# A change to a kernel

A Trainium2 kernel in raw Bass. Each change is traced through the code before it is run; then its result is given, and at the end why.

## The inputs

From the reference program:

~~~python
D_MODEL = 1024
BATCH = 1
SEQ = 512
DEPTH = 2
CTX_LEN = 256
GRID_W = 64
Q_BLOCK = 128
RET_CHUNK = 128
ROPE_BASE = 10000.0
NORM_EPS = 1e-6
N_MOD = 6
RET_HEADS = 4
RET_DK = 128
RET_DV = 256
RET_DECAY_START = 5.0
RET_BWD_OFFSET = 0.5
MLA_HEADS = 8
MLA_Q_RANK = 256
MLA_KV_RANK = 256
MLA_NOPE = 64
MLA_ROPE = 32
MLA_V = 128
GQA_HEADS = 8
GQA_KV_HEADS = 2
GQA_HD = 128
FFN_HIDDEN = ((8 * D_MODEL + 3 * 256 - 1) // (3 * 256)) * 256
RET_W = RET_HEADS * RET_DV
MLA_W = MLA_HEADS * MLA_V
GQA_W = GQA_HEADS * GQA_HD
N_BRANCH = 3
IN_SIZES = (
    RET_HEADS * RET_DK,
    RET_HEADS * RET_DK,
    RET_W,
    RET_W,
    MLA_Q_RANK,
    MLA_KV_RANK,
    MLA_ROPE,
    GQA_W,
    GQA_KV_HEADS * GQA_HD,
    GQA_KV_HEADS * GQA_HD,
    N_BRANCH * D_MODEL,
)
IN_DIM = sum(IN_SIZES)
kernel_name = 'hybrid_ret_mla_gqa_dit_trunk'
_drawn_inputs = setup_inputs
def setup_inputs(seed: int = 0) -> dict:
    key = jax.random.key(seed)
    ks = jax.random.split(key, 22)
    f32 = jnp.float32
    D = D_MODEL
    def normal(k, shape, s=1.0):
        return jax.random.normal(k, shape, f32) * s
    def dense(k, shape, fan_in, gain=1.0):
        return jax.random.normal(k, shape, f32) * (gain * fan_in ** -0.5)
    def norm_gain(k, shape):
        return 1.0 + 0.02 * jax.random.normal(k, shape, f32)
    return {
        'x': normal(ks[0], (BATCH, SEQ, D)),
        'c': normal(ks[1], (BATCH, D)),
        'ctx': normal(ks[2], (BATCH, CTX_LEN, D)),
        'c_ctx': normal(ks[3], (D,)),
        'w_mod': dense(ks[4], (DEPTH, D, N_MOD * D), D, 0.5),
        'b_mod': normal(ks[5], (DEPTH, N_MOD * D), 0.02),
        'g_mix': norm_gain(ks[6], (DEPTH, D)),
        'w_in': dense(ks[7], (DEPTH, D, IN_DIM), D),
        'g_mla_q': norm_gain(ks[8], (DEPTH, MLA_Q_RANK)),
        'g_mla_kv': norm_gain(ks[9], (DEPTH, MLA_KV_RANK)),
        'w_mla_qb': dense(ks[10], (DEPTH, MLA_Q_RANK, MLA_HEADS * (MLA_NOPE + MLA_ROPE)), MLA_Q_RANK),
        'w_mla_kvb': dense(ks[11], (DEPTH, MLA_KV_RANK, MLA_HEADS * (MLA_NOPE + MLA_V)), MLA_KV_RANK),
        'g_gqa_q': norm_gain(ks[12], (DEPTH, GQA_HD)),
        'g_gqa_k': norm_gain(ks[13], (DEPTH, GQA_HD)),
        'w_ret_o': dense(ks[14], (DEPTH, RET_W, D), RET_W),
        'w_mla_o': dense(ks[15], (DEPTH, MLA_W, D), MLA_W),
        'w_gqa_o': dense(ks[16], (DEPTH, GQA_W, D), GQA_W),
        'w_out': dense(ks[17], (DEPTH, D, D), D),
        'g_ffn': norm_gain(ks[18], (DEPTH, D)),
        'w_ffn_in': dense(ks[19], (DEPTH, D, 2 * FFN_HIDDEN), D),
        'w_ffn_out': dense(ks[20], (DEPTH, FFN_HIDDEN, D), FFN_HIDDEN),
        'g_final': norm_gain(ks[21], (D,)),
    }
def setup_inputs(seed=0):
    import zlib
    import numpy as np
    out = dict(_drawn_inputs(seed))
    spreads = {}
    factors = {'g_mix': 8.0,
     'g_mla_q': 8.0,
     'g_mla_kv': 8.0,
     'w_mla_qb': 2.944,
     'g_gqa_q': 8.0,
     'g_gqa_k': 8.0,
     'g_ffn': 6.684,
     'g_final': 2.743}
    for name, (base, spread) in spreads.items():
        noise = np.random.default_rng([zlib.crc32(name.encode()), seed]).standard_normal(out[name].shape)
        drawn = base * np.exp(spread * noise) if base else spread * noise
        out[name] = jnp.asarray(drawn.astype(out[name].dtype))
    for name, factor in factors.items():
        out[name] = (out[name] * factor).astype(out[name].dtype)
    return out
~~~

## The kernel

This version passes the check below. Parts that the changes do not touch are left out, as marked.

~~~python
from contextlib import ExitStack
import numpy as np
import concourse.bass as bass
from concourse import mybir
F32 = mybir.dt.float32
F32R = mybir.dt.float32r
ALU = mybir.AluOpType
ACT = mybir.ActivationFunctionType
AX = mybir.AxisListType
P = 128
D = 1024
LAT = 512
CTX = 256
TOK = LAT + CTX
DEPTH = 2
KT = D // P
# ... lines 17 to 19 left out
RET_HEADS, RET_DK, RET_DV = 4, 128, 256
MLA_HEADS, MLA_RANK, MLA_NOPE, MLA_ROPE, MLA_V = 8, 256, 64, 32, 128
MLA_QK = MLA_NOPE + MLA_ROPE
RKT = MLA_RANK // P
GQA_HEADS, GQA_KV, GQA_HD = 8, 2, 128
FFN = 2816
FT = FFN // P
# ... lines 27 to 35 stand in the diff
NCONST = 4
O_RQ = 0
O_RK = O_RQ + RET_HEADS * RET_DK
O_RV = O_RK + RET_HEADS * RET_DK
O_RG = O_RV + RET_HEADS * RET_DV
# ... lines 41 to 45 left out
O_GV = O_GK + GQA_KV * GQA_HD
O_GATE = O_GV + GQA_KV * GQA_HD
G_LAYER = 2 * KT + 2 * RKT + 2
G_FINAL = DEPTH * G_LAYER
NGAIN = G_FINAL + KT
DEC1 = LAT + 3 * P
DEC2 = LAT + P
DEC = DEC1 + DEC2
def add(a, b, times=1):
    out = dict(a)
    for name, n in b.items():
        out[name] = out.get(name, 0) + n * times
# ... lines 58 to 64 stand in the diff
LAG = {"s_rinv": 1, "s_pn": 1, "t_ready": 2, "t_hi": 2, "t_lo": 2, "y_ready": 2, "y_hi": 2, "y_lo": 2}
def attention(nq, first=0, last=0):
    out = {name: nq for name in ("s_ready", "s_max", "s_nm", "s_exp")}
    for name, lag in LAG.items():
        out[name] = (nq // 2 if name[0] == "y" else nq) + lag * (last - first)
# ... lines 70 to 75 left out
def plan():
    phases, now = [], {"f_lo": 2, "y_lo": 1, "m_add": 1}
    def phase(kind, layer, turns, per, once=(), **args):
        nonlocal now
        once = dict(once)
        phases.append(dict(kind=kind, layer=layer, turns=turns, per=per, base=dict(now), once=once, **args))
        now = add(add(now, once), per, turns)
    for layer in range(DEPTH):
        full = layer < DEPTH - 1
        nt = TOK if full else LAT
        nq = nt // P
        units = 8 if full else 6
# ... lines 88 to 92 left out
        phase("mods", layer, 0, {}, {"mod": 1 + layer}, gains=range(1 + layer))
        summed = {"sq_used": 1, "n_std": 1, "n_rstd": 1, "n_diag": 1, "n_bc": 1}
        if layer:
            phase("summed", layer, 0, {}, summed, nt=TOK)
        phase("norm", layer, 0, {}, norm, nt=TOK, first=True)
        phase("mla_in", layer, 0, {}, total(
            {"chunk": 6, "free0": 3, "free1": 2, "v_stat": 2, "v_std": 2, "v_rstd": 2,
# ... lines 100 to 126 stand in the diff
        phase("out", layer, KT // 2, total({"chunk": 2, "free0": 1, "free1": 1}, sums, *[VECTOR] * (2 * nmod)),
              nt=nt, kt=KT, mod=2, nmod=nmod, j0=5 * KT, home=0, sums=True)
        if layer == 0:
            phase("mods", layer, 0, {}, {"mod": 1}, gains=(1,))
        phase("summed", layer, 0, {}, summed, nt=nt)
        phase("norm", layer, 0, {}, norm, nt=nt, first=False)
        for g, (t0, n) in enumerate(GROUPS):
            phase("ffn", layer, n // 2, {"chunk": 4, "free0": 2, "free1": 2, "f_hi": 2, "f_lo": 2},
                  nt=nt, paired=g == 0)
            nmod = 2 - 2 * layer
# ... lines 137 to 148 left out
    def __init__(self, ph, i=0, end=False):
# ... lines 150 to 152 left out
    def v(self, name, k=0):
        per = self.per.get(name, 0)
        at = self.base.get(name, 0) + k
        return at + self.i * per if per else at
# ... lines 157 to 160 left out
class Tiles:
    def __init__(self, at, ka, nq, first):
        self.at, self.ka, self.nq, self.first = at, ka, nq, first
    def v(self, name, m):
        n = self.nq // 2 if name[0] == "y" else self.nq
        return self.at.v(name, self.ka * n + m + 1 + (0 if self.first else LAG.get(name, 0)))
    def steps(self, last):
# ... lines 168 to 170 left out
    def prob(self, m):
# ... lines 172 to 184 left out
def build(nc, a):
    ctx = ExitStack()
    with ctx:
# ... lines 188 to 190 left out
        def sem(name):
            if name not in sems:
                sems[name] = ctx.enter_context(nc.semaphore(name))
            return sems[name]
        at = (nc.sbuf_base + 31) // 32 * 32
# ... lines 196 to 198 left out
        at = (nc.sbuf_base + 31) // 32 * 32
        early = nc.alloc_sbuf_tensor_at("early", [P, EARLY, CH], F32, offset=at)
        hh, hl = sb("hh", [P, KT, TOK], F32R), sb("hl", [P, KT, TOK], F32R)
        at = (nc.sbuf_base + 31) // 32 * 32
        yh, yl = sb("yh", [P, KT, TOK], F32R), sb("yl", [P, KT, TOK], F32R)
        side = nc.alloc_sbuf_tensor_at("side", [P, KT, TOK], F32, offset=at)
        raw = sb("raw", [P, 2, CH])
        wh, wl = sb("wh", [P, 2, CH], F32R), sb("wl", [P, 2, CH], F32R)
        kh, kl = sb("kh", [P, TOK], F32R), sb("kl", [P, TOK], F32R)
        qh, ql = sb("qh", [P, TOK], F32R), sb("ql", [P, TOK], F32R)
        q2h, q2l = sb("q2h", [P, TOK], F32R), sb("q2l", [P, TOK], F32R)
        vh, vl = sb("vh", [P, 2, TOK], F32R), sb("vl", [P, 2, TOK], F32R)
        tmp = sb("tmp", [P, 3, TOK])
        prob = sb("prob", [P, 4, TOK])
        pth, ptl = sb("pth", [P, 6, 2 * P], F32R), sb("ptl", [P, 6, 2 * P], F32R)
        rope = sb("rope", [P, 2, LAT])
        at = (nc.sbuf_base + 31) // 32 * 32
        fence = sb("fence", [P, DEC + 8])
        dec = nc.alloc_sbuf_tensor_at("dec", [P, DEC], F32, offset=at)
# ... lines 218 to 235 left out
        ps = ctx.enter_context(nc.psum_tensor("ps", [P, 8 * LAT], F32))
        BANK = LAT
        def home(kind, i, k=0):
# ... lines 239 to 244 left out
        def pair(slot):
            return ps[:, 2 * BANK * slot:2 * BANK * slot + TOK]
# ... lines 247 to 252 left out
        FOLD = (6 * BANK, 7 * BANK)
        vh_f = vh[:, :, :].rearrange("p a b -> p (a b)")
# ... lines 255 to 262 stand in the diff
        @block.sync
        def _(sp):
# ... lines 265 to 277 left out
        def _(act):
            def split(at, k):
                s = at.slot(k)
                act.wait_ge(sem(f"raw_in{s}"), at.half(k) * 16)
                used = at.v("chunk", k - 1)
                if not isinstance(used, int) or used > 0:
                    act.wait_ge(sem("product"), used)
                act.activation(wh[:, s, :], raw[:, s, :], ACT.Copy).then_inc(sem("w_hi"), 1)
            def plain(at, kc, slot, dst, rows=P, nt=TOK):
                act.wait_ge(sem("product"), at.v("chunk", kc + 1))
                act.activation(dst[0:rows, 0:nt], pair(slot)[0:rows, 0:nt], ACT.Copy).then_inc(sem("e_hi"), 1)
            def std(at, k, nt, n, rows=P):
                act.wait_ge(sem("v_stat"), at.v("v_stat", k + 1))
                act.activation(tmp[0:rows, 2, 0:nt], pair(AUX)[0:rows, 0:nt], ACT.Sqrt, bias=eps[0:rows, :],
                               scale=1.0 / n).then_inc(sem("v_std"), 1)
            def roped(at, kc, kv, kf, slot, dst, rows, r0, nt, scale=1.0, before=lambda: None):
                act.wait_ge(sem("product"), at.v("chunk", kc + 1))
                act.wait_ge(sem("v_lo"), at.v("v_lo", kv))
                act.activation(tmp[0:rows, 0, 0:nt], pair(slot)[0:rows, 0:nt], ACT.Copy,
                               scale=scale).then_inc(sem(f"free{slot}"), 1)
                before()
                act.wait_ge(sem("v_full"), at.v("v_full", kf + 1))
                act.activation(dst[r0:rows, 0:nt], tmp[r0:rows, 0, 0:nt], ACT.Copy).then_inc(sem("v_hi"), 1)
# ... lines 301 to 305 left out
            def attend(at, ka, nt, scale, home, fill=lambda n: None, first=False, last=False):
                c = Tiles(at, ka, nt // P, first)
                for n in range(c.steps(last)):
                    if n < c.nq:
# ... lines 310 to 315 left out
                        act.activation(prob[:, c.prob(n), 0:w], ps[:, s0:s0 + w], ACT.Exp, bias=nm[:, n:n + 1],
                                       scale=scale(n), accum_out=rs[:, n:n + 1]).then_inc(sem("s_exp"), 1)
# ... lines 318 to 321 left out
                    if c.has(m):
                        st = c.span(m)
                        act.wait_ge(sem("t_ready"), c.v("t_ready", m))
                        act.activation(pth[:, 0:st, (m % 2) * P:(m % 2) * P + P],
                                       ps[:, TRANS:TRANS + st * P].rearrange("p (s q) -> p s q", q=P),
                                       ACT.Copy).then_inc(sem("t_hi"), 1)
            def y_hi(c, b, home):
                col = 2 * P * (b % (c.nq // 2))
# ... lines 330 to 348 stand in the diff
                q, pieces, k, v = mla_steps(nt // P, raws)
                ck = c0 + 1 + raws
                def fill(n):
                    if query and n == q:
                        split(at, c0 + 1)
                        act.wait_ge(sem("product"), at.v("chunk", c0 + 1))
                        act.wait_ge(sem("v_lo"), at.v("v_lo", kp))
                        act.activation(tmp[:, 0, 0:nt], pair(0)[:, 0:nt], ACT.Copy).then_inc(sem("free0"), 1)
                    for j, steps in enumerate(pieces):
# ... lines 358 to 364 stand in the diff
                    if query and n == k:
                        act.wait_ge(sem("k_ready"), at.v("k_ready", kp + 1))
                        act.activation(keys[par][0][0:MLA_NOPE, :], pair(0)[0:MLA_NOPE, :], ACT.Copy).then_inc(
# ... lines 368 to 373 left out
            def gqa_query(at, c0, f0, kq, kg, par, nt, layer, raws=GQA_RAWS, query=True):
                col = layer * G_LAYER + 2 * KT + 2 * RKT
                qs, pieces = gqa_steps(nt // P, raws)
                def fill(n):
# ... lines 378 to 383 left out
                        act.wait_ge(sem("product"), at.v("chunk", c0 + 1))
                        act.wait_ge(sem("v_lo"), at.v("v_lo", kq))
                        act.activation(tmp[:, 0, 0:nt], pair(0)[:, 0:nt], ACT.Copy, scale=gains[:, col:col + 1])
                        act.activation(tmp[:, 2, 0:nt], pair(0)[:, 0:nt], ACT.Square).then_inc(sem("free0"), 1)
                    if query and n == 2:
                        act.wait_ge(sem("v_stat"), at.v("v_stat", kq + 1))
                        act.activation(qsc[:, par, 0:nt // P], ps[:, QSUM:QSUM + nt // P], ACT.Sqrt,
                                       bias=eps[:, :], scale=1.0 / GQA_HD).then_inc(sem("v_std"), 1)
                    if query and n == 3:
                        act.wait_ge(sem("v_full"), at.v("v_full", kq + 1))
                        act.activation(queries[par][0][:, 0:nt], tmp[:, 0, 0:nt], ACT.Copy).then_inc(
# ... lines 395 to 401 stand in the diff
                    sem("m_in"), 16)
            def mod_row(at, km):
                act.wait_ge(sem("m_prod"), at.v("m_prod", km + 1))
                act.activation(tmp[:, 2, (km % 2) * P:(km % 2 + 1) * P], ps[:, ROW:ROW + P],
                               ACT.Copy).then_inc(sem("m_row"), 1)
            def root(at, n, dst, src):
                if at.v("chunk") < NCHUNK:
# ... lines 409 to 429 left out
            for ph in PHASES:
# ... lines 431 to 466 left out
                            act.wait_ge(sem("product"), at.v("chunk", 2 * j + k + 1))
                            if j:
                                act.wait_ge(sem("v_lo"), at.v("v_lo", 2))
# ... lines 470 to 478 left out
                                           ACT.Copy).then_inc(sem("v_hi"), 1)
# ... lines 480 to 483 left out
                        sem("v_hi"), 1)
                elif kind in ("mla_first", "gqa_first"):
                    head, scale = heads(ph)
# ... lines 487 to 491 left out
                elif kind in ("mla", "gqa"):
                    head, scale = heads(ph)
# ... lines 494 to 500 left out
                elif kind in ("mla_last", "gqa_last"):
                    head, scale = heads(ph)
                    attend(at, 0, nt, scale(1), home(kind, MLA_HEADS // 2 - 1, 1),
                           head(at, 0, 0, 0, 0, 0, query=False), last=True)
                elif kind == "gqa_in":
                    act.wait_ge(sem("free1"), at.v("free1"))
                    act.dma_start(rope[:, :, :], a["rope"][0]).then_inc(sem("tab_in"), 16)
                    for j in range(GQA_KV):
                        split(at, 2 * j + 1)
                        act.wait_ge(sem("product"), at.v("chunk", 2 * j + 1))
                        act.wait_ge(sem("v_lo"), at.v("v_lo", j))
                        act.activation(tmp[:, 0, :], pair(0)[:, :], ACT.Copy)
                        act.activation(tmp[:, 1, :], pair(0)[:, :], ACT.Square).then_inc(sem("free0"), 1)
                        split(at, 2 * j + 2)
                        act.wait_ge(sem("product"), at.v("chunk", 2 * j + 2))
                        act.activation(prob[:, 0, :], pair(1)[:, :], ACT.Copy).then_inc(sem("free1"), 1)
                        std(at, j, TOK, GQA_HD)
                        act.wait_ge(sem("vt"), at.v("vt", j + 1))
                        act.activation(vh[:, j, :], pair(1)[:, :], ACT.Copy).then_inc(sem("vt_hi"), 1)
                        act.wait_ge(sem("v_full"), at.v("v_full", j + 1))
# ... lines 521 to 527 stand in the diff
                            if ph["nmod"]:
                                mod_load(2 * i + (ph["j0"] + k))
                            split(t, k + 1)
                            act.wait_ge(sem("g_in"), t.v("g_in", k + 1) * 16)
# ... lines 532 to 538 stand in the diff
                    act.wait_ge(sem("v_lo"), at.v("v_lo"))
                    load_gate(at, 0, ph["g0"])
                    with act.Fori(0, turns - 1) as i:
                        turn(i)
# ... lines 543 to 548 stand in the diff
                        act.dma_start(dec[:, :], a["dec"][bass.ds(i, 1)].rearrange("a p n -> (a p) n")).then_inc(
# ... lines 550 to 576 stand in the diff
                            act.wait_ge(sem("rs_sd"), t.v("rs_sd", u + 1))
                            if u >= 3:
                                act.wait_ge(sem("rs_used"), t.v("rs_used", u - 2))
                            act.activation(pth_f[:, (u % 3) * LAT:(u % 3) * LAT + w], prob[:, u % 3, 0:w],
                                           ACT.Copy).then_inc(sem("rs_hi"), 1)
                        act.wait_ge(sem("rs_used"), t.v("rs_used", units))
                        for e in range(2):
# ... lines 584 to 590 stand in the diff
                        for e in range(2):
                            act.wait_ge(sem("v_full"), t.v("v_full", 3 + e))
                            act.activation(yh[:, bass.ds(2 * i + e, 1), 0:nt], prob[:, e, 0:nt],
                                           ACT.Copy).then_inc(sem("v_hi"), 1)
# ... lines 595 to 598 left out
                    act.wait_ge(sem("mg_add"), at.v("mg_add"))
# ... lines 600 to 633 left out
                            act.wait_ge(sem("product"), t.v("chunk", 2 * k + 1))
                            act.wait_ge(sem("free1"), t.v("free1", k - 1))
                            act.activation(tmp[:, k, 0:nt], pair(0)[:, 0:nt], ACT.Silu).then_inc(sem("free0"), 1)
                            split(t, 2 * k + 2)
                            act.wait_ge(sem("free1"), t.v("free1", k + 1))
# ... lines 639 to 650 left out
        def _(dve):
            def split(at, k):
                s = at.slot(k)
                dve.wait_ge(sem("w_hi"), at.v("chunk", k + 1))
                dve.tensor_tensor(wl[:, s, :], raw[:, s, :], wh[:, s, :].bitcast(F32), ALU.subtract).then_inc(
                    sem("w_lo"), 1)
# ... lines 657 to 664 left out
            def roped(at, kv, kp, slot, kfree, hi, lo, r0, nt):
                dve.wait_ge(sem(f"free{slot}"), at.v(f"free{slot}", kfree))
                cosine(at, r0)
                sine(at, kp, r0)
                dve.wait_ge(sem("v_full"), at.v("v_full", kv[1] + 1))
                dve.wait_ge(sem("v_hi"), at.v("v_hi", kv[0] + 1))
                dve.tensor_tensor(lo[r0:P, 0:nt], tmp[r0:P, 0, 0:nt], hi[r0:P, 0:nt].bitcast(F32),
                                  ALU.subtract).then_inc(sem("v_lo"), 1)
# ... lines 673 to 718 left out
                                  ALU.add).then_inc(sem("v_full"), 1)
            def query_lo(at, kv, par, nt):
                dve.wait_ge(sem("v_full"), at.v("v_full", kv + 1))
                dve.wait_ge(sem("v_hi"), at.v("v_hi", kv + 1))
                dve.tensor_tensor(queries[par][1][:, 0:nt], tmp[:, 0, 0:nt],
                                  queries[par][0][:, 0:nt].bitcast(F32), ALU.subtract).then_inc(
                    sem("v_lo"), 1)
# ... lines 726 to 731 left out
                        dve.wait_ge(sem("free0"), at.v("free0", f0 + 1))
# ... lines 733 to 756 left out
                        dve.wait_ge(sem("free0"), at.v("free0", f0 + 1))
# ... lines 758 to 778 left out
                                  ALU.add).then_inc(sem("m_add"), 1)
# ... lines 780 to 786 left out
            for ph in PHASES:
# ... lines 788 to 794 left out
                                      ALU.add).then_inc(sem("m_add"), 1)
                elif kind == "mods":
                    dve.wait_ge(sem("m_add"), at.v("m_add"))
# ... lines 798 to 841 left out
                elif kind == "mla_in":
                    for j, nt_j in enumerate((TOK if layer < DEPTH - 1 else LAT, TOK)):
# ... lines 844 to 847 left out
                        for k in range(RKT):
                            col = g0 + 2 * KT + j * RKT + k
# ... lines 850 to 854 left out
                            dve.wait_ge(sem("v_hi"), at.v("v_hi", 2 * j + k + 1))
                            dve.tensor_tensor(ranks[:, j, 1, k, 0:nt_j], tmp[:, k, 0:nt_j],
                                              ranks[:, j, 0, k, 0:nt_j].bitcast(F32), ALU.subtract).then_inc(
                                sem("v_lo"), 1)
# ... lines 859 to 864 left out
                    dve.wait_ge(sem("v_hi"), at.v("v_hi", 6))
                    dve.tensor_tensor(k2l[rows, :], tmp[rows, 0, :], k2h[rows, :].bitcast(F32),
                                      ALU.subtract).then_inc(sem("v_lo"), 1)
                elif kind in ("mla_first", "gqa_first"):
                    head, scale = heads(ph)
# ... lines 870 to 874 left out
                elif kind in ("mla", "gqa"):
                    head, scale = heads(ph)
# ... lines 877 to 883 left out
                elif kind in ("mla_last", "gqa_last"):
                    head, scale = heads(ph)
                    attend(at, 0, nt, scale(1), home(kind, MLA_HEADS // 2 - 1, 1),
                           head(at, 0, 0, 0, 0, 0, query=False), last=True)
                elif kind == "gqa_in":
                    tabs += 1
                    dve.wait_ge(sem("tab_in"), 16 * tabs)
                    for j in range(GQA_KV):
# ... lines 892 to 894 left out
                        col = g0 + 2 * KT + 2 * RKT + 1
# ... lines 896 to 903 left out
                elif kind == "merge":
                    with dve.Fori(0, turns) as i:
                        t = At(ph, i)
                        for k in range(2):
                            split(t, k + 1)
                            dve.wait_ge(sem("g_sig"), t.v("g_sig", k + 1))
                            dve.wait_ge(sem("product"), t.v("chunk", k + 1))
                            z = xz[:, bass.ds(2 * i + k, 1), 0:nt]
                            dve.tensor_tensor(z if ph["first"] else prob[:, k:k + 1, 0:nt],
                                              pair(k)[:, 0:nt].unsqueeze(1), tmp[:, k:k + 1, 0:nt],
                                              ALU.mult).then_inc(sem(f"free{k}"), 1)
                            if not ph["first"]:
                                dve.wait_ge(sem(f"free{k}"), t.v(f"free{k}", 1))
                                dve.tensor_tensor(z, z, prob[:, k:k + 1, 0:nt], ALU.add).then_inc(sem("mg_add"), 1)
                                dve.wait_ge(sem("mg_add"), t.v("mg_add", k + 1))
                            if ph["nmod"]:
                                mod_add(t, k, 0, 2 * i + (ph["j0"] + k))
                elif kind == "ret":
# ... lines 922 to 937 stand in the diff
                            w = LAT if u < 6 else CTX
                            d0 = (3 * P - P * u if u < 4 else DEC1 + P - P * (u - 4) if u < 6
                                  else 3 * P - P * (u - 6))
                            dve.wait_ge(sem("rs_ready"), t.v("rs_ready", u + 1))
                            if u >= 3:
                                dve.wait_ge(sem("rs_lo"), t.v("rs_lo", u - 2))
# ... lines 944 to 950 stand in the diff
                                              ALU.mult).then_inc(sem(f"free{e}"), 1)
                        dve.wait_ge(sem("v_std"), t.v("v_std", 1))
# ... lines 953 to 959 stand in the diff
                            dve.wait_ge(sem("v_full"), t.v("v_full", 3 + e))
                            dve.wait_ge(sem("v_hi"), t.v("v_hi", 3 + e))
                            dve.tensor_tensor(yl[:, bass.ds(2 * i + e, 1), 0:nt], prob[:, e:e + 1, 0:nt],
                                              yh[:, bass.ds(2 * i + e, 1), 0:nt].bitcast(F32),
                                              ALU.subtract).then_inc(sem("v_lo"), 1)
# ... lines 965 to 974 left out
                    dve.wait_ge(sem("m_add"), at.v("m_add"))
# ... lines 976 to 986 left out
                            dve.wait_ge(sem("product"), t.v("chunk", k + 1))
# ... lines 988 to 1011 left out
                            dve.wait_ge(sem("free0"), t.v("free0", k + 1))
                            dve.wait_ge(sem("product"), t.v("chunk", 2 * k + 2))
                            dve.wait_ge(sem("f_lo"), t.v("f_lo", k - 1))
                            dve.tensor_tensor(prob[:, k, 0:nt], pair(1)[:, 0:nt], tmp[:, k, 0:nt],
                                              ALU.mult).then_inc(sem("free1"), 1)
# ... lines 1017 to 1042 left out
            pool.memset(mark[:, 3:4], 0.0).then_inc(sem("m_add"), 1)
# ... lines 1044 to 1047 left out
                    pool.wait_ge(sem("product"), at.v("chunk"))
# ... lines 1049 to 1085 left out
        def _(pe):
# ... lines 1087 to 1091 left out
            def project(at, kc, slot, kfree, mov, kts, nt, cut, rows=P, kt0=0, ktn=None, done=True, piece=False, late={}):
                s = at.slot(kc)
                if kfree is not None and (at.base.get(f"free{slot}", 0) + kfree > 0 or not isinstance(at.i, int)):
                    pe.wait_ge(sem(f"free{slot}"), at.v(f"free{slot}", kfree))
                pe.wait_ge(sem("w_lo"), at.v("chunk", kc + 1))
                for kt in range(kts):
                    g = kt0 + kt
                    if g in late:
                        pe.wait_ge(sem(late[g][0]), late[g][1])
                    outs = [(pair(slot)[0:rows, r0:r1], (r0, r1)) for r0, r1 in ranges(nt)]
                    ins = three(outs, [w[:, s, cut(kt if piece else g)] for w in (wh, wl)],
                                [lambda c, x=x: x(g, c) for x in mov], g == 0, g == (ktn or kts) - 1)
                if done:
                    ins.then_inc(sem("product"), 1)
                return ins
# ... lines 1107 to 1119 left out
                            ins.then_inc(sem("product"), 1)
# ... lines 1121 to 1184 left out
                pe.wait_ge(sem("m_add"), at.v("m_add", km - 1))
                pe.matmul(ps[:, FOLD[km % 2]:FOLD[km % 2] + 2], tmp[:, 2, (km % 2) * P:(km % 2 + 1) * P],
                          sel[:, :], start=True, stop=True).then_inc(sem("m_fold"), 1)
            def gate(at, kc, f, steps, n, nt):
                if n in steps:
                    j, w = steps.index(n), KT // len(steps)
                    project(at, kc, 0, None if j else f, H, w, nt, whole, kt0=j * w, ktn=KT,
                            done=j == len(steps) - 1)
            def mla_head(at, c0, f0, kp, nt, raws=MLA_RAWS, query=True):
                q, pieces, k, v = mla_steps(nt // P, raws)
                ck, fk = c0 + 1 + raws, f0 + 1 + raws
                s = at.slot(ck)
                def fill(n):
# ... lines 1198 to 1204 stand in the diff
                        for kt in range(RKT):
                            ins = three([(pair(0)[0:MLA_NOPE, r0:r1], (r0, r1)) for r0, r1 in ranges(TOK)],
# ... lines 1207 to 1209 left out
                    if query and n == v:
                        pe.wait_ge(sem("free0"), at.v("free0", fk + 1))
# ... lines 1212 to 1217 left out
                        ins.then_inc(sem("product"), 1)
# ... lines 1219 to 1225 left out
                        pe.wait_ge(sem("free0"), at.v("free0", f0 + 1))
# ... lines 1227 to 1240 left out
            for ph in PHASES:
# ... lines 1242 to 1287 left out
                    pe.wait_ge(sem("v_lo"), at.v("v_lo"))
# ... lines 1289 to 1291 left out
                    pe.wait_ge(sem("v_lo"), at.v("v_lo", 1))
# ... lines 1293 to 1300 left out
                            pe.wait_ge(sem("v_lo"), t.v("v_lo", k))
# ... lines 1302 to 1304 left out
                    pe.wait_ge(sem("v_lo"), at.v("v_lo"))
                    attend(at, 0, 1, nt, heads(ph)(at, 0, 0, 0, query=False), last=True)
                elif kind == "gqa_in":
                    pe.wait_ge(sem("m_add"), at.v("m_add"))
# ... lines 1309 to 1313 left out
                        pe.wait_ge(sem("free0"), at.v("free0", j + 1))
                        stats(at, tmp, (1,), TOK, j)
                        pe.wait_ge(sem("free1"), at.v("free1", j + 1))
# ... lines 1317 to 1320 left out
                elif kind == "merge":
                    with pe.Fori(0, turns) as i:
                        t = At(ph, i)
                        for k in range(2):
                            if k == 0:
                                pe.wait_ge(sem("v_lo"), at.v("v_lo"))
                                pe.wait_ge(sem("y_lo"), at.v("y_lo"))
                            for r in range(2):
                                project(t, k, k, None if r else 0, Y, KT // 2, nt, whole, kt0=r * KT // 2, ktn=KT,
                                        done=r == 1)
                                if ph["nmod"]:
                                    (mod_fold if r else mod_row)(t, k)
                elif kind == "ret":
# ... lines 1334 to 1356 stand in the diff
                            if u >= 3:
                                pe.wait_ge(sem("rs_sd"), t.v("rs_sd", u - 2))
                            tile = u if u < 6 else u - 2
                            r0, r1 = span(u)
                            three([(ps[:, (4 + u % 3) * BANK:(4 + u % 3) * BANK + r1 - r0], (r0, r1))],
                                  [x[:, tile * P:(tile + 1) * P] for x in (kh, kl)],
                                  [lambda c, x=x: x[:, c[0]:c[1]] for x in (qh, ql)], True, True).then_inc(
                                sem("rs_ready"), 1)
# ... lines 1365 to 1378 left out
                        pe.wait_ge(sem("y_sq"), t.v("y_sq", 2))
# ... lines 1380 to 1441 left out
def stream_of(w):
    out = np.zeros((NCHUNK, P, CH), np.float32)
    n = 0
    def put(m, at=0, step=P):
        nonlocal n
        kt, cols = m.shape[0] // P, m.shape[1]
        out[n].reshape(P, CH // step, step)[:, :kt, at:at + cols] = m.reshape(kt, P, cols).transpose(1, 0, 2)
        n += 1
# ... lines 1450 to 1456 left out
    for layer in range(DEPTH):
        win = w["w_in"][layer]
        col = lambda o, k=0, c=P: win[:, o + k * P:o + k * P + c]
        for o in (O_CQ, O_CKV):
            for k in range(RKT):
                put(col(o, k))
# ... lines 1463 to 1495 stand in the diff
                put(col(O_RG, 2 * h + e))
        merge("w_ret_o")
        for m in range(KT):
            put(w["w_out"][layer][:, m * P:(m + 1) * P])
# ... lines 1500 to 1536 left out
~~~

## The check

Each version is built for the chip and then run in the instruction-level simulator with its race detector on. The run must end, and the outputs must be finite and agree with the reference within bounds. A version can fail by a data race, a semaphore race, a deadlock, NaN or inf, wrong values, a read of memory that it has not written, or a refusal by the build. The simulator fills memory that was never written with NaN and refuses most reads of bytes that still belong to an earlier tile.

## Change 1, to the kernel above

~~~diff
--- before.py
+++ after.py
@@ -27,9 +27,8 @@
 GROUPS = [(0, 8), (8, 8), (16, 6)]
 N_MOD = 6
 EARLY = 2 * KT
-NGATE = 3 * KT
-GATE_ORDER = (1, 2, 0)
-MLA_RAWS, GQA_RAWS = 2, 1
+NRAW = 4 * KT
+MLA_RAWS, GQA_RAWS = 2, 2
 CH = KT * P
 STRIP = 32
 NSTRIP = P // STRIP
@@ -58,7 +57,7 @@
     return out
 PLAIN = {"e_hi": 1}
 VECTOR = {"m_in": 1, "m_prod": 1, "m_row": 1, "m_fold": 1, "m_add": 1}
-GATED = {"chunk": 1, "free0": 1, "g_out": 1}
+SPILLED = {"chunk": 1, "free0": 1, "g_out": 1}
 VALUES = {"vt": 1, "vt_hi": 1, "vt_lo": 1}
 ROPED = {"v_c": 1, "v_s": 2, "v_full": 1, "v_hi": 1, "v_lo": 1}
 NORMED = {"v_stat": 1, "v_std": 1, "v_rstd": 1, "v_norm": 1}
@@ -100,27 +99,27 @@
              "v_norm": 4, "v_hi": 5, "v_lo": 5, "tab": 1}, ROPED))
         head = total({"chunk": 2, "free0": 3, "k_ready": 1}, PLAIN, PLAIN, ROPED)
         att = attention(nq)
-        raws = [GATED] * MLA_RAWS
+        raws = [SPILLED] * MLA_RAWS
         phase("mla_first", layer, 0, {}, total(head, head, *raws, attention(nq, first=1)), nt=nt)
         phase("mla", layer, MLA_HEADS // 2 - 1, total(head, head, att, att, *raws, *raws), nt=nt)
         phase("mla_last", layer, 0, {}, total(*raws, attention(nq, last=1)), nt=nt)
         nmod = 1 - layer
         merge = total({"chunk": 2, "free0": 1, "free1": 1, "mg_add": 2, "g_in": 2, "g_sig": 2}, *[VECTOR] * (2 * nmod))
         phase("merge", layer, KT // 2, add(merge, {"mg_add": -2}), nt=nt, first=True, nmod=nmod, j0=2 * KT,
-              g0=NGATE * layer)
+              g0=NRAW * layer, gs=2)
         phase("gqa_in", layer, 0, {}, total(
             {"tab": 1}, *[total({"chunk": 2, "free0": 1, "free1": 1}, VALUES, ROPED, NORMED)] * GQA_KV))
         query = total({"chunk": 1, "free0": 1}, NORMED, ROPED)
-        raws = [GATED] * GQA_RAWS
+        raws = [SPILLED] * GQA_RAWS
         phase("gqa_first", layer, 0, {}, total(query, query, *raws, attention(nq, first=1)), nt=nt)
         phase("gqa", layer, GQA_HEADS // 2 - 1, total(query, query, att, att, *raws, *raws), nt=nt)
         phase("gqa_last", layer, 0, {}, total(*raws, attention(nq, last=1)), nt=nt)
-        phase("merge", layer, KT // 2, merge, nt=nt, first=False, nmod=nmod, j0=3 * KT, g0=NGATE * layer + KT)
+        phase("merge", layer, KT // 2, merge, nt=nt, first=False, nmod=nmod, j0=3 * KT, g0=NRAW * layer + 2 * KT, gs=1)
         phase("ret", layer, RET_HEADS, total(
-            {"chunk": 6, "free0": 4, "free1": 4, "dec": 1, "rs_ready": units, "rs_sd": units,
+            {"chunk": 4, "free0": 3, "free1": 3, "dec": 1, "g_in": 2, "rs_ready": units, "rs_sd": units,
              "rs_hi": units, "rs_lo": units, "rs_used": units, "v_stat": 1, "v_std": 1, "v_rstd": 1,
-             "y_sq": 2, "v_full": 2, "v_hi": 2, "v_lo": 2}, ROPED, ROPED, VALUES), nt=nt)
-        phase("merge", layer, KT // 2, merge, nt=nt, first=False, nmod=nmod, j0=4 * KT, g0=NGATE * layer + 2 * KT)
+             "y_sq": 2, "v_full": 2, "v_hi": 2, "v_lo": 2}, ROPED, ROPED, VALUES), nt=nt, g0=NRAW * layer + 1)
+        phase("merge", layer, KT // 2, merge, nt=nt, first=False, nmod=nmod, j0=4 * KT, g0=NRAW * layer + 3 * KT, gs=1)
         phase("z", layer, 0, {}, {"z_hi": KT, "z_lo": KT}, nt=nt)
         phase("zero", layer, 0, {}, {"o_acc": 2})
         sums = {"o_sq": 2, "o_acc": 2}
@@ -255,8 +254,8 @@
         vl_f = vl[:, :, :].rearrange("p a b -> p (a b)")
         pth_f = pth[:, :, :].rearrange("p a b -> p (a b)")
         ptl_f = ptl[:, :, :].rearrange("p a b -> p (a b)")
-        gspill = nc.dram_tensor("gspill", (DEPTH * NGATE, P, TOK), F32, kind="Internal").ap()
-        def gate_row(j):
+        gspill = nc.dram_tensor("gspill", (DEPTH * NRAW, P, TOK), F32, kind="Internal").ap()
+        def spilled(j):
             return gspill[bass.ds(j, 1)].rearrange("a p n -> (a p) n")
         xspill = nc.dram_tensor("xspill", (D, TOK), F32, kind="Internal").ap()
         block = ctx.enter_context(nc.Block())
@@ -330,19 +329,19 @@
                 act.wait_ge(sem("y_ready"), c.v("y_ready", b))
                 act.activation(yh[:, bass.ds(home(b), 1), col:col + 2 * P], ps[:, OUTS:OUTS + 2 * P],
                                ACT.Copy).then_inc(sem("y_hi"), 1)
-            def gate_out(at, kc, f, kg, nt):
+            def spill(at, kc, f, kg, nt, full):
                 act.wait_ge(sem("product"), at.v("chunk", kc + 1))
                 out = at.v("g_out", kg)
                 if not isinstance(out, int) or out > 0:
                     act.wait_ge(sem("g_out"), out * 16)
-                if nt > LAT:
-                    stage, row = prob[:, 3, 0:nt], gate_row(out)
-                    act.activation(stage, pair(0)[:, 0:nt], ACT.Copy).then_inc(sem("free0"), 1)
+                if full:
+                    stage, row, value = prob[:, 3, 0:nt], spilled(out), pair(0)[:, 0:nt]
                 else:
-                    stage = side[:, 0:2, LAT:TOK]
-                    row = gate_row(out)[:, 0:LAT].rearrange("p (a n) -> p a n", a=2)
-                    act.activation(stage, pair(0)[:, 0:nt].rearrange("p (a n) -> p a n", a=2), ACT.Copy).then_inc(
-                        sem("free0"), 1)
+                    a = nt // (TOK - LAT)
+                    stage = side[:, 0:a, LAT:TOK]
+                    row = spilled(out)[:, 0:nt].rearrange("p (a n) -> p a n", a=a)
+                    value = pair(0)[:, 0:nt].rearrange("p (a n) -> p a n", a=a)
+                act.activation(stage, value, ACT.Copy).then_inc(sem("free0"), 1)
                 act.wait_ge(sem("free0"), at.v("free0", f + 1))
                 act.dma_start(row, stage).then_inc(sem("g_out"), 16)
             def mla_head(at, c0, f0, kp, kg, par, nt, raws=MLA_RAWS, query=True):
@@ -358,7 +357,7 @@
                         if n == steps[0]:
                             split(at, c0 + query + j + 1)
                         if n == steps[-1]:
-                            gate_out(at, c0 + query + j, f0 + query + j, kg + j, nt)
+                            spill(at, c0 + query + j, f0 + query + j, kg + j, (nt, TOK)[j], nt > LAT)
                     if query and n == q + 2:
                         act.wait_ge(sem("v_full"), at.v("v_full", kp + 1))
                         act.activation(queries[par][0][:, 0:nt], tmp[:, 0, 0:nt], ACT.Copy).then_inc(sem("v_hi"), 1)
@@ -395,7 +394,7 @@
                             sem("v_hi"), 1)
                     for j, steps in enumerate(pieces):
                         if n == steps[-1]:
-                            gate_out(at, c0 + query + j, f0 + query + j, kg + j, nt)
+                            spill(at, c0 + query + j, f0 + query + j, kg + j, nt, nt > LAT)
                 return fill
             def mod_load(j):
                 act.dma_start(mraw[:, :], a["wmod"][bass.ds(j, 1)].rearrange("a p n -> (a p) n")).then_inc(
@@ -521,7 +520,7 @@
                         act.activation(keys[j][0][:, :], tmp[:, 0, :], ACT.Copy).then_inc(sem("v_hi"), 1)
                 elif kind == "merge":
                     def load_gate(t, k, j):
-                        act.dma_start(tmp[:, k, 0:nt], gate_row(j)[:, 0:nt]).then_inc(sem("g_in"), 16)
+                        act.dma_start(tmp[:, k, 0:nt], spilled(j)[:, 0:nt]).then_inc(sem("g_in"), 16)
                     def turn(i, last=False):
                         t = At(ph, i)
                         for k in range(2):
@@ -532,7 +531,7 @@
                             act.activation(tmp[:, k, 0:nt], tmp[:, k, 0:nt], ACT.Sigmoid).then_inc(sem("g_sig"), 1)
                             if not (last and k):
                                 act.wait_ge(sem(f"free{1 - k}"), t.v(f"free{1 - k}", k))
-                                load_gate(t, 1 - k, 2 * i + (ph["g0"] + k + 1))
+                                load_gate(t, 1 - k, 2 * ph["gs"] * i + (ph["g0"] + ph["gs"] * (k + 1)))
                             if ph["nmod"]:
                                 mod_row(t, k)
                     act.wait_ge(sem("g_out"), at.v("g_out") * 16)
@@ -543,6 +542,7 @@
                     turn(turns - 1, last=True)
                 elif kind == "ret":
                     act.wait_ge(sem("free1"), at.v("free1"))
+                    act.wait_ge(sem("mg_add"), at.v("mg_add"))
                     split(at, 1)
                     def turn(i, last=False):
                         t = At(ph, i)
@@ -550,27 +550,23 @@
                             sem("dec_in"), 16)
                         act.wait_ge(sem("v_lo"), t.v("v_lo"))
                         for e in range(2):
-                            if e:
-                                split(t, 2)
-                            act.wait_ge(sem("product"), t.v("chunk", e + 1))
-                            act.activation(prob[:, e, :], pair(e)[:, :], ACT.Copy).then_inc(sem(f"free{e}"), 1)
-                        split(t, 3)
-                        act.wait_ge(sem("product"), t.v("chunk", 3))
+                            act.dma_start(prob[:, e, :], spilled(4 * i + (ph["g0"] + 2 * e))).then_inc(sem("g_in"), 16)
+                        act.wait_ge(sem("product"), t.v("chunk", 1))
                         act.activation(tmp[:, 0, 0:nt], pair(0)[:, 0:nt], ACT.Copy).then_inc(sem("free0"), 1)
+                        split(t, 2)
                         act.wait_ge(sem("vt"), t.v("vt", 1))
                         act.activation(vh_f[:, :], ps[:, 5 * BANK:8 * BANK], ACT.Copy).then_inc(sem("vt_hi"), 1)
-                        split(t, 4)
                         act.wait_ge(sem("v_full"), t.v("v_full", 1))
                         act.activation(qh[:, 0:nt], tmp[:, 0, 0:nt], ACT.Copy).then_inc(sem("v_hi"), 1)
-                        roped(t, 3, 1, 1, 1, kh, P, 0, TOK, scale=RET_DK ** -0.5, before=lambda: split(t, 5))
+                        roped(t, 1, 1, 1, 1, kh, P, 0, TOK, scale=RET_DK ** -0.5, before=lambda: split(t, 3))
                         for e in range(2):
-                            act.wait_ge(sem("product"), t.v("chunk", 5 + e))
+                            act.wait_ge(sem("product"), t.v("chunk", 3 + e))
                             if e == 0:
                                 act.wait_ge(sem("v_lo"), t.v("v_lo", 2))
                             act.activation(tmp[:, 1 + e, 0:nt], pair(e)[:, 0:nt], ACT.Silu).then_inc(
                                 sem(f"free{e}"), 1)
                             if e == 0:
-                                split(t, 6)
+                                split(t, 4)
                         units = 8 if nt > LAT else 6
                         for u in range(units):
                             w = LAT if u < 6 else CTX
@@ -584,7 +580,7 @@
                             act.activation((tmp[:, 0, 0:nt], prob[:, 2, 0:nt])[e], pair(e)[:, 0:nt],
                                            ACT.Square).then_inc(sem("y_sq"), 1)
                         if not last:
-                            split(t, 7)
+                            split(t, 5)
                         act.wait_ge(sem("v_stat"), t.v("v_stat", 1))
                         act.activation(prob[:, 2, 0:nt], pair(AUX)[:, 0:nt], ACT.Sqrt, bias=eps[:, :],
                                        scale=1.0 / RET_DV).then_inc(sem("v_std"), 1)
@@ -922,16 +918,14 @@
                     split(at, 1)
                     def turn(i, last=False):
                         t = At(ph, i)
-                        for k in range(2, 4):
-                            split(t, k)
+                        split(t, 2)
                         dve.wait_ge(sem("vt_hi"), t.v("vt_hi", 1))
                         dve.tensor_tensor(vl_f[:, :], ps[:, 5 * BANK:8 * BANK], vh_f[:, :].bitcast(F32),
                                           ALU.subtract).then_inc(sem("vt_lo"), 1)
+                        roped(t, (0, 0), 0, 0, 1, qh, ql, 0, nt)
+                        split(t, 3)
+                        roped(t, (1, 1), 1, 1, 1, kh, kl, 0, TOK)
                         split(t, 4)
-                        roped(t, (0, 0), 0, 0, 2, qh, ql, 0, nt)
-                        split(t, 5)
-                        roped(t, (1, 1), 1, 1, 2, kh, kl, 0, TOK)
-                        split(t, 6)
                         units = 8 if nt > LAT else 6
                         dve.wait_ge(sem("dec_in"), t.v("dec", 1) * 16)
                         for u in range(units):
@@ -944,7 +938,7 @@
                             dve.tensor_tensor(prob[:, u % 3, 0:w], ps[:, (4 + u % 3) * BANK:(4 + u % 3) * BANK + w],
                                               dec[:, d0:d0 + w], ALU.mult).then_inc(sem("rs_sd"), 1)
                         if not last:
-                            split(t, 7)
+                            split(t, 5)
                         for e in range(2):
                             dve.wait_ge(sem("y_sq"), t.v("y_sq", e + 1))
                             dve.tensor_tensor(prob[:, e, 0:nt], pair(e)[:, 0:nt], tmp[:, 1 + e, 0:nt],
@@ -953,7 +947,7 @@
                         dve.reciprocal(prob[:, 2, 0:nt], prob[:, 2, 0:nt]).then_inc(sem("v_rstd"), 1)
                         dve.wait_ge(sem("v_rstd"), t.v("v_rstd", 1))
                         for e in range(2):
-                            dve.wait_ge(sem(f"free{e}"), t.v(f"free{e}", 4))
+                            dve.wait_ge(sem(f"free{e}"), t.v(f"free{e}", 3))
                             dve.tensor_tensor(prob[:, e, 0:nt], prob[:, e, 0:nt], prob[:, 2, 0:nt],
                                               ALU.mult).then_inc(sem("v_full"), 1)
                         for e in range(2):
@@ -1198,7 +1192,7 @@
                     if query and n == q:
                         project(at, c0, 0, f0, R[0], RKT, nt, whole)
                     for j, steps in enumerate(pieces):
-                        gate(at, c0 + query + j, f0 + query + j, steps, n, nt)
+                        gate(at, c0 + query + j, f0 + query + j, steps, n, (nt, TOK)[j])
                     if query and n == k:
                         pe.wait_ge(sem("free0"), at.v("free0", fk))
                         pe.wait_ge(sem("w_lo"), at.v("chunk", ck + 1))
@@ -1334,23 +1328,21 @@
                     units = 8 if nt > LAT else 6
                     with pe.Fori(0, turns) as i:
                         t = At(ph, i)
-                        for e in range(2):
-                            project(t, e, e, 0, H, KT, TOK, whole)
-                        project(t, 2, 0, 1, H, KT, nt, whole)
+                        project(t, 0, 0, 0, H, KT, nt, whole)
                         pe.wait_ge(sem("v_std"), t.v("v_std"))
                         pe.wait_ge(sem("v_lo"), t.v("v_lo"))
-                        pe.wait_ge(sem("free1"), t.v("free1", 1))
+                        pe.wait_ge(sem("g_in"), t.v("g_in", 2) * 16)
                         for tt in range(TOK // P):
                             for e in range(2):
                                 c0 = 5 * BANK + (2 * tt + e) * P
                                 ins = pe.transpose(ps[:, c0:c0 + P], prob[:, e, tt * P:(tt + 1) * P], ident[:, :])
                         ins.then_inc(sem("vt"), 1)
-                        project(t, 3, 1, 1, H, KT, TOK, whole)
-                        project(t, 4, 0, 2, H, KT, nt, whole)
-                        project(t, 5, 1, 2, H, KT, nt, whole)
+                        project(t, 1, 1, 0, H, KT, TOK, whole)
+                        for e in range(2):
+                            project(t, 2 + e, e, 1, H, KT, nt, whole)
                         pe.wait_ge(sem("v_lo"), t.v("v_lo", 2))
                         for e in range(2):
-                            pe.wait_ge(sem(f"free{e}"), t.v(f"free{e}", 3))
+                            pe.wait_ge(sem(f"free{e}"), t.v(f"free{e}", 2))
                         def span(u):
                             return (0, LAT) if u < 6 else (LAT, TOK)
                         def score(u):
@@ -1463,33 +1455,35 @@
         kr = split_rope(np.pad(col(O_KR, 0, MLA_ROPE), ((0, 0), (MLA_NOPE, 0))), MLA_NOPE)
         for k in range(2):
             put(kr[k * D // 2:(k + 1) * D // 2])
-        def gate(j):
-            put(col(O_GATE + GATE_ORDER[j // KT] * D, j % KT))
+        def gate(branch, m):
+            put(col(O_GATE + branch * D, m))
+        def latent_raws(j):
+            gate(1, j)
+            put(col(O_RV, j))
+        def grouped_raws(j):
+            for r in (2 * j, 2 * j + 1):
+                gate((2, 0)[r // KT], r % KT)
         def merge(name):
             for m in range(KT):
                 put(w[name][layer][:, m * P:(m + 1) * P])
         for h in range(MLA_HEADS):
             step = MLA_NOPE + MLA_V
             put(split_rope(w["w_mla_qb"][layer][:, h * MLA_QK:(h + 1) * MLA_QK], MLA_NOPE))
-            for j in range(MLA_RAWS if h else 0):
-                gate(MLA_RAWS * (h - 1) + j)
+            if h:
+                latent_raws(h - 1)
             put(w["w_mla_kvb"][layer][:, h * step:(h + 1) * step], step=256)
-        for j in range(MLA_RAWS):
-            gate(MLA_RAWS * (MLA_HEADS - 1) + j)
+        latent_raws(MLA_HEADS - 1)
         merge("w_mla_o")
         for kv in range(GQA_KV):
             put(split_rope(col(O_GK, kv), 0))
             put(col(O_GV, kv))
         for h in range(GQA_HEADS):
             put(split_rope(col(O_GQ, h % GQA_KV * (GQA_HEADS // GQA_KV) + h // GQA_KV), 0))
-            for j in range(GQA_RAWS if h else 0):
-                gate(MLA_RAWS * MLA_HEADS + GQA_RAWS * (h - 1) + j)
-        for j in range(GQA_RAWS):
-            gate(MLA_RAWS * MLA_HEADS + GQA_RAWS * (GQA_HEADS - 1) + j)
+            if h:
+                grouped_raws(h - 1)
+        grouped_raws(GQA_HEADS - 1)
         merge("w_gqa_o")
         for h in range(RET_HEADS):
-            for e in range(2):
-                put(col(O_RV, 2 * h + e))
             put(split_rope(col(O_RQ, h), 0))
             put(split_rope(col(O_RK, h), 0))
             for e in range(2):
~~~

### Trace

1. Hunks in order.
- Constants: `NRAW = 4 * KT` (32) replaces `NGATE`, and `GQA_RAWS` goes from 1 to 2.
- `plan`: `GATED` becomes `SPILLED`; merges gain `gs`; `ret` drops to chunk 4, free0 3, free1 3, and gains g_in 2 and a `g0`.
- `gspill` grows to 64 rows of [128, 768]; `gate_row` becomes `spilled`.
- ACT `spill` gets a `full` flag and a three-piece `side` stage; MLA passes `(nt, TOK)[j]`.
- ACT merge uses a stride of `gs`.
- ACT `ret`: new `mg_add` wait, two DMAs from `gspill` into `prob[:, e, :]`, renumbered splits and products.
- DVE `ret`: renumbered splits and free counts.
- PE MLA: `gate` over `(nt, TOK)[j]`. PE `ret`: two projections removed, a `g_in` wait added.
- `stream_of`: retention value columns move among the MLA raws; gates are reordered.

2. Weight stream against counts. Per layer, GQA raws go from 8 to 16 chunks and `ret` from 24 to 16, so the total stays level. `ret` consumes rq, rk and two rg per head: four puts, matching `"chunk": 4`. An MLA head puts qb, gate(1, j), RV j, kvb, matching query, raw 0, raw 1, `ck = c0 + 1 + raws`. Slot parity inside loops needs an even count: the `gqa` turn has 2 + 4 = 6 and `ret` has 4. Both are even.

3. Do the spill rows meet their readers? `latent_raws(j)` gives row 2j the branch 1 gate and row 2j+1 value block j. The first merge has g0 = 32·layer, gs = 2: first load is row 0, then `2 * ps * i` read as `2 * ph["gs"] * i + g0 + gs*(k+1)` gives 2, 4 for i = 0 and 14 for i = 3, k = 0, with the final load skipped. These are the even rows. `grouped_raws` fills rows 16–23 with branch 2 and 24–31 with branch 0; later merges start at 16 and 24 with gs = 1. `ret` reads 4i + 1 + 2e: rows 1, 3 for head 0 and 13, 15 for head 3, which are blocks 2h + e. Layer 1 starts at g_out = 32 = NRAW. Every row agrees.

4. Does layer 1 write all 768 columns of a value row? There nt = 512, and `ret` loads the whole row. PE uses `(nt, TOK)[j]`, so raw 1 projects 768 columns into `pair(0)`, banks 0 and 1. ACT gets nt = 768 with full = False: a = 768 // 256 = 3, stage `side[:, 0:3, 512:768]`, value split as three by 256. The row receives 768 columns. Raw 0 has a = 2 and writes 512, which the merge reads as `[:, 0:nt]`. No unwritten bytes are loaded.

5. Does row 2 of `side` hit live data? `side` overlays `yh`, and layer 1 attention writes `yh` columns below 512 only; `merge` and `ret` use `0:nt` as well. Columns 512:768 are therefore free, like rows 0 and 1 already were. Successive stages are separated by `act.wait_ge(sem("g_out"), out * 16)`, which demands every previous spill's completion. The activation finishes before the DMA by the `free0` wait. In layer 0 the stage is `prob[:, 3]`, with the same g_out wait. The rotation in `c.prob` is left out, but the full test is still nt > LAT.

6. DRAM write before read for values. Each merge ACT stream has `act.wait_ge(sem("g_out"), at.v("g_out") * 16)` before any gate load, and `ret` comes later on that same issuing stream. The full count is the state in which the Trainium skill's DMA page says the data has landed. The value reads are ordered.

7. Can the new DMA overwrite `prob[:, 0:2]` while in use? First trip: the GQA merge has DVE write `prob[:, k]` and read it in the add that increments `mg_add`; ACT now waits the complete `mg_add` total before the loop. Middle trip: the last uses are the `yh` copies, then DVE subtractions into `yl`, which wait v_hi and raise v_lo. ACT waits `t.v("v_lo")` before the DMAs; that is 4 per trip (two ropes plus two). Scores in `prob[:, u % 3]` precede those on DVE, and ACT's reads are ahead of `v_hi`. It closes.

8. DMA to PE: both loads raise g_in by 16, and PE waits `t.v("g_in", 2) * 16`, the total of both, so two transfers sharing the semaphore cannot satisfy it early. Score writes by DVE into `prob[:, 0]` need `rs_ready`, issued on PE after the transposes. `ret` adds 8 to g_in; the next merge takes its base from the plan, and its 8 loads equal 2 × 4 counts.

9. PE lost the wait `free1` 1 before writing banks 5–7. It guarded the staging copies, now replaced by g_in. Does bank 7 still hold a fold from the merge that DVE has not read? `project(t, 0, ...)` waits w_lo for index 0, whose split is the prior phase's, so that alone does not pass the last `mod_add`. A further wait is needed: g_in count 2 comes from DMAs issued after ACT waited `mg_add`, which DVE raises before the last `mod_add`, so that does not pass it either.

10. Correction of that gap: is index 0 really split before the last `mod_add`? The merge splits k + 1 at the top of each k, so in the last trip k = 1 the index 2 split (the `ret` index 0) precedes `mod_add(t, 1, ...)`. In the old code the index 1 projection required DVE's `split(at, 1)` of `ret`, after that `mod_add`. Now the transposes follow only index 0. Which bank does the last fold use? `FOLD = (6 * BANK, 7 * BANK)`; the `ret` transposes write 5·BANK to 8·BANK, bank 7 included. The remaining PE waits are `v_std` and `v_lo` at base, unraised by the merge.

11. Does another line order it? In the last k of the layer 0 merge, PE runs `mod_fold(t, 1)`, which waits only `m_add` for km − 1 and writes bank 7. DVE then reads bank 7 in `mod_add`. ACT's `ret` start waits `free1` and `mg_add`; in DVE's printed merge both increments stand ahead of `mod_add`. Lines 1334 to 1356 show no `m_add` wait at `ret` on PE, though the hunk starts at `units`; 1333 is the `elif`, and the lines before `units` (1330s) show none in the printed part. PE line order from the diff: `units`, `Fori`, `project(t, 0)`, `v_std`, `v_lo`, `g_in`, transposes. Nothing passes the last m_add. For nmod = 1 (layer 0) the pair is PE write, DVE read on bank 7, all partitions, first trip.

12. Would timing matter? PE needs project 0 and two value DMAs, microseconds, while `mod_add` is a short op; values would probably be right. A detector judging by ordering still sees a transpose over an unordered read. The body of `mod_add` is left out apart from its final `ALU.add` and `m_add`; its position after `mg_add` in the loop is printed.

13. Remaining `ret` chain: free0 rises by copy, silu, DVE multiply (3), free1 by rope copy, silu, multiply (3). `roped` waits 1, PE waits 2 before outputs, DVE waits 3. Splits 2 to 5 pair with products 1 to 4; split 3 sits in `before`, ahead of the v_full wait, so DVE's `split(t, 3)` is fed. No cycle appears. `gqa_steps` with two raws is left out.

14. Ranking: the unordered bank 7 access, transposes in `ret` trip 0 of layer 0 against the last `mod_add`, comes first and does not depend on hidden step tables. Numbers, rows and counts otherwise agree. The forecast is a data race, tempered by the unseen body of `mod_add`.

Verdict before the run: it fails with a data race (chance of passing: 35 in 100).

### Result

The version failed with a data race.

~~~text
PsumBankConflict: PSUM bank conflict (core 0): PE WRITE(ps) and the earlier DVE READ(ps) both use PSUM bank 7, partitions 0-31, and nothing orders them: the earlier instruction is DVE instruction #737 and engine PE is only synchronized with DVE instructions through #736.
Prior Instruction I-5256 : DVE TensorTensor out=[dt.float32@mods_set:R[DVE_tmp_5267][[192, 128], [1, 2]]] in=[dt.float32@ps_set+3584:[[4096, 128], [1, 2]], dt.float32@bmod_set:R[DVE_tmp_5261][[96, 128], [1, 1], [0, 2]]] op=AluOpType.add  update:S[m_add]++1
Current Instruction I-12343 :  PE Matmult out=[dt.float32@ps_set+3584:[[4096, 128], [1, 128]]] in=[dt.float32@ident_set:[[128, 128], [1, 128]], dt.float32@prob_set+512:[[3072, 128], [1, 128]]] start_tensor_calc=True stop_tensor_calc=True is_transpose=True tile_size=(128, 128) tile_position=(0, 0) 
~~~

## Trying a fix

Step 11 of the trace found it: the message's PE transpose writes bank 7 at ps+3584, which is `7 * BANK`, while DVE #737, the last `mod_add` before `ret`, reads the fold there. PE is ordered only through #736. A repair must make PE wait for the whole `m_add` count before the transposes.

~~~diff
--- before.py
+++ after.py
@@ -1332,4 +1332,5 @@
                         pe.wait_ge(sem("v_std"), t.v("v_std"))
                         pe.wait_ge(sem("v_lo"), t.v("v_lo"))
+                        pe.wait_ge(sem("m_add"), at.v("m_add"))
                         pe.wait_ge(sem("g_in"), t.v("g_in", 2) * 16)
                         for tt in range(TOK // P):
~~~

`m_add` rises on the reading DVE instruction itself, so its full base count places that read before every transpose. `ret` adds nothing to `m_add`, so the count is the same in each trip, and the last `mod_add` needs nothing that PE does in `ret`: no cycle arises. `gqa_in` already waits this way. What remains is a second fault in left-out parts, such as `gqa_steps` with two raws, that the early stop hid. Chance of passing: 80 in 100.

The patched version passed the check.

The pass confirms that the missing `m_add` order was the only fault the check meets in the printed inputs' run; the patched version was not run on a chip. The patch cures it: the wait counts the increment carried by the reading DVE instruction. The sentence before the run that a repair must wait for `m_add` is too strict: any PE wait before the transposes that is passed only after the last `mod_add` orders them, such as the `w_lo` wait for index 1. It gives up only the overlap of the transposes with that read, and `project(t, 0, ...)` stays free of it. All of the change's projections and spills stay.

## Why change 1 failed

The rule is that two engines may touch one PSUM bank in the same 32-partition quadrant only when one access is ordered before the other. It comes from the Trainium skill's PSUM page, where a TensorE write and a VectorE read on one bank and quadrant at once raise a hardware error, so a chip is exposed if they overlap; not run. The earlier kernel ran `project(t, 1, ...)` before the transposes, and its `w_lo` needed DVE's `split(at, 1)` of `ret`, issued after `mod_add`.

The trace in hindsight. The forecast was right. Steps 9 to 11 decided it. Step 10's "The remaining PE waits are `v_std` and `v_lo`" is incomplete: `project(t, 0, 0, 0, ...)` also waits `free0` at base, which the merge raises, though ahead of the last `mod_add`. Step 11's "waits only `m_add`" for `mod_fold` is not supported, because lines above its printed wait are left out. Step 12's "values would probably be right" is a guess, not run. Step 3's `2 * ps * i` does not stand in the diff, whose term is `2 * ph["gs"] * i`; the rows it derives are right. The row, count and slot sums recount correctly. The result settles the doubt over the hidden `mod_add` body: it reads bank 7. The pass of the patched version settles step 13's doubt over the hidden `gqa_steps` as far as the simulator goes.

To carry over. When projections ahead of a PSUM write are removed or moved behind it, list which instructions of other engines each wait that no longer precedes the write implied, and check that the remaining waits still pass the last access by another engine to every bank written.
